# A change to a kernel

A Trainium2 kernel in Tile for eight cores. Each change is traced through the code before it is run; then its result is given, and at the end why.

## The inputs

From the reference program:

~~~python
D_MODEL = 1024
BATCH = 1
SEQ = 512
DEPTH = 2
N_EVEN = (DEPTH + 1) // 2
N_ODD = DEPTH // 2
D_FF = 2816
POOL_WINDOWS = (2, 4, 8, 16)
POOL_GROUPS = len(POOL_WINDOWS)
POOL_DIM = D_MODEL // 2
POOL_GROUP_DIM = POOL_DIM // POOL_GROUPS
MLA_HEADS = 8
QK_NOPE_DIM = D_MODEL // 16
QK_ROPE_DIM = D_MODEL // 32
QK_HEAD_DIM = QK_NOPE_DIM + QK_ROPE_DIM
V_HEAD_DIM = D_MODEL // 16
Q_LORA_RANK = 3 * D_MODEL // 8
KV_LORA_RANK = D_MODEL // 4
ROPE_THETA = 10000.0
Q_BLOCK = 128
MIX_IN_EVEN = POOL_DIM + Q_LORA_RANK + KV_LORA_RANK + QK_ROPE_DIM
MIX_OUT_EVEN = POOL_DIM + MLA_HEADS * V_HEAD_DIM
CONV_DIM = D_MODEL
CONV_WIDTH = 3
NORM_EPS = 1e-6
kernel_name = "hybrid_pool_mla_shortconv_macaron"
_drawn_inputs = setup_float32
def setup_float32(seed: int = 0) -> dict:
    key = jax.random.key(0)
    ks = iter(jax.random.split(key, 32))
    def dense(shape, fan_in):
        return jax.random.normal(next(ks), shape, jnp.float32) * (fan_in ** -0.5)
    def gain(shape):
        return 1.0 + 0.05 * jax.random.normal(next(ks), shape, jnp.float32)
    return {
        "x": jax.random.normal(next(ks), (BATCH, SEQ, D_MODEL), jnp.float32),
        "ffn1_norm": gain((DEPTH, D_MODEL)),
        "ffn1_w_gate": dense((DEPTH, D_MODEL, D_FF), D_MODEL),
        "ffn1_w_up": dense((DEPTH, D_MODEL, D_FF), D_MODEL),
        "ffn1_w_down": dense((DEPTH, D_FF, D_MODEL), D_FF),
        "mix_norm": gain((DEPTH, D_MODEL)),
        "ffn2_norm": gain((DEPTH, D_MODEL)),
        "ffn2_w_gate": dense((DEPTH, D_MODEL, D_FF), D_MODEL),
        "ffn2_w_up": dense((DEPTH, D_MODEL, D_FF), D_MODEL),
        "ffn2_w_down": dense((DEPTH, D_FF, D_MODEL), D_FF),
        "a_w_in": dense((N_EVEN, D_MODEL, MIX_IN_EVEN), D_MODEL),
        "a_q_a_norm": gain((N_EVEN, Q_LORA_RANK)),
        "a_w_q_up": dense((N_EVEN, Q_LORA_RANK, MLA_HEADS * QK_HEAD_DIM), Q_LORA_RANK),
        "a_kv_a_norm": gain((N_EVEN, KV_LORA_RANK)),
        "a_w_kv_up": dense((N_EVEN, KV_LORA_RANK, MLA_HEADS * (QK_NOPE_DIM + V_HEAD_DIM)), KV_LORA_RANK),
        "a_q_head_norm": gain((N_EVEN, QK_HEAD_DIM)),
        "a_k_head_norm": gain((N_EVEN, QK_HEAD_DIM)),
        "a_w_pool": dense((N_EVEN, POOL_GROUPS, POOL_GROUP_DIM, POOL_GROUP_DIM), POOL_GROUP_DIM),
        "a_pool_scale": gain((N_EVEN, POOL_DIM)),
        "a_w_out": dense((N_EVEN, MIX_OUT_EVEN, D_MODEL), MIX_OUT_EVEN),
        "c_w_in": dense((N_ODD, D_MODEL, 3 * CONV_DIM), D_MODEL),
        "c_conv_w": dense((N_ODD, CONV_WIDTH, CONV_DIM), CONV_WIDTH),
        "c_w_out": dense((N_ODD, CONV_DIM, D_MODEL), CONV_DIM),
    }
def setup_float32(seed=0):
    import zlib
    import numpy as np
    out = dict(_drawn_inputs(seed))
    spreads = {}
    factors = {'a_q_a_norm': 8.0,
     'a_kv_a_norm': 5.918,
     'a_q_head_norm': 8.0,
     'a_k_head_norm': 8.0,
     'ffn2_norm': 7.751,
     'a_pool_scale': 7.855}
    for name, (base, spread) in spreads.items():
        noise = np.random.default_rng([zlib.crc32(name.encode()), seed]).standard_normal(out[name].shape)
        drawn = base * np.exp(spread * noise) if base else spread * noise
        out[name] = __import__('jax').numpy.asarray(drawn.astype(out[name].dtype))
    for name, factor in factors.items():
        out[name] = (out[name] * factor).astype(out[name].dtype)
    return out
def setup_inputs():
    return {k: jnp.asarray(v).astype(jnp.bfloat16) for k, v in setup_float32(0).items()}
~~~

## The kernel

This version passes the check below.

~~~python
import numpy as np
import ml_dtypes
import concourse.bass as bass
import concourse.tile as tile
from concourse import mybir
from concourse.expressions_rust import smin
BF = mybir.dt.bfloat16
HF = mybir.dt.float16
F32 = mybir.dt.float32
I32 = mybir.dt.int32
ALU = mybir.AluOpType
ACTF = mybir.ActivationFunctionType
AX = mybir.AxisListType
G8 = [list(range(8))]
ALL = ("core_a", "core_b", "hbm")
D = 1024
S = 512
NB = 2
T = S // NB
TO = T // 8
NT = T // 128
FFS = 352
EPS = 1e-6
MT = (128, 128, 96)
def input_shard_spec():
    col = (None, None, ALL)
    return {
        "ffn1_w_gate": col, "ffn1_w_up": col, "ffn1_w_down": (None, ALL, None),
        "ffn2_w_gate": col, "ffn2_w_up": col, "ffn2_w_down": (None, ALL, None),
        "a_w_q_up": col, "a_w_kv_up": col,
        "a_w_pool": (None, ("core_a", "core_b"), None, "hbm"),
        "a_pool_scale": (None, ALL),
        "c_conv_w": col,
        "c_w_out": (None, ALL, None),
    }
def _tables():
    bf = ml_dtypes.bfloat16
    pos = np.arange(S, dtype=np.float32)
    inv = (10000.0 ** (-np.arange(0, 32, 2, dtype=np.float32) / 32)).astype(np.float32)
    ang = pos[:, None] * inv[None, :]
    cos, sin = np.cos(ang).T, np.sin(ang).T
    ct = np.ones((96, S), np.float32)
    st = np.zeros((96, S), np.float32)
    ct[64:80], ct[80:96] = cos, cos
    st[64:80], st[80:96] = -sin, sin
    ident = np.eye(128, dtype=np.float32)
    q = np.arange(128)
    mask = np.where(q[None, :] <= q[:, None], 0.0, -1e30).astype(np.float32)
    band = np.zeros((4, 128, 3, 128), np.float32)
    for g, w in enumerate((2, 4, 8, 16)):
        for to in range(128):
            for ti in range(max(0, to - w + 1), to + 1):
                band[g, ti, 0, to] += 1.0 / min(to + 1, w)
                band[g, ti, 1, to] += 1.0 / w
            band[g, to, 0, to] -= 1.0
            band[g, to, 1, to] -= 1.0
            for ti in range(to - w + 1, 0):
                band[g, 128 + ti, 2, to] += 1.0 / w
    sel = np.zeros((128, 2, 96), np.float32)
    for i in range(32):
        sel[96 + i, 0, 64 + i] = 1.0
        sel[96 + i, 1, 64 + (i + 16) % 32] = 1.0
    cc = np.zeros((128, 8), np.float32)
    cc[:, 0] = 1.0 / 96
    cc[:, 1] = EPS / 384
    cc[:, 2] = 1.0 / 256
    cc[96:, 3] = 1.0 / 96
    cb = np.concatenate([ident, mask, sel.reshape(128, 192), cc,
                         np.full((128, 128), 1.0 / D, np.float32)], axis=1)
    return (np.concatenate([ct, st], axis=1), cb.astype(bf), ident,
            band.reshape(4 * 128, 384).astype(bf))
def kernel(tc, ins, outs):
    nc = tc.nc
    out = outs[0]
    V, A, PE, P, SP = nc.vector, nc.scalar, nc.tensor, nc.gpsimd, nc.sync
    t_rot, t_cb, t_id, t_band = _tables()
    d_rot = nc.inline_tensor(t_rot, name="t_rot")
    d_cb = nc.inline_tensor(t_cb, name="t_cb")
    d_id = nc.inline_tensor(t_id, name="t_id")
    d_band = nc.inline_tensor(t_band, name="t_band")
    from contextlib import ExitStack
    with ExitStack() as es:
        const = es.enter_context(tc.sbuf_pool(name="const", bufs=1))
        wp = es.enter_context(tc.sbuf_pool(name="wp", bufs=4))
        act = es.enter_context(tc.sbuf_pool(name="act", bufs=2))
        ex = es.enter_context(tc.sbuf_pool(name="ex", bufs=2))
        ps = es.enter_context(tc.psum_pool(name="ps", bufs=2))
        warm = const.tile([128, 1], F32, name="warm")
        V.memset(warm[:], 0.0)
        A.activation(out=warm[:], in_=warm[:], func=ACTF.Tanh)
        xt = []
        cb = const.tile([128, t_cb.shape[1]], BF, name="cb")
        def load_x(i):
            t = act.tile([128, D], BF, name="xtok", bufs=4)
            SP.dma_start(out=t[:], in_=ins["x"][0, i * 128:(i + 1) * 128, :])
            xt.append(t)
        W = {}
        def load_gu(idx, after=None, pieces=2):
            l, f = divmod(idx, 2)
            n = "ffn%d" % (f + 1)
            st = 8 // pieces
            for nm in ("gate", "up"):
                w = wp.tile([128, 8, FFS], BF, name="w_" + nm)
                if after is not None:
                    V.tensor_copy(out=w[0:1, 0, 0:1], in_=after)
                src = ins[n + "_w_" + nm][l].rearrange("(k p) f -> p k f", p=128)
                for i in range(pieces):
                    SP.dma_start(out=w[:, i * st:(i + 1) * st, :], in_=src[:, i * st:(i + 1) * st, :])
                W[idx, nm] = w
        def load_d(idx, after=None):
            l, f = divmod(idx, 2)
            n = "ffn%d" % (f + 1)
            w = wp.tile([128, 3, D], BF, name="w_down")
            if after is not None:
                V.tensor_copy(out=w[0:1, 0, 0:1], in_=after)
            src = ins[n + "_w_down"][l]
            SP.dma_start(out=w[:, 0:2, :], in_=src[0:256, :].rearrange("(k p) f -> p k f", p=128))
            SP.dma_start(out=w[0:96, 2, :], in_=src[256:352, :])
            W[idx, "down"] = w
        A.dma_start(out=cb[:], in_=d_cb[:, :])
        load_x(0)
        load_x(1)
        gains_raw = const.tile([48, 128], BF, name="gains_raw")
        for j, nm in enumerate(("ffn1_norm", "mix_norm", "ffn2_norm")):
            A.dma_start(out=gains_raw[j * 16:(j + 1) * 16, :],
                        in_=ins[nm][:, :].rearrange("l (k p) -> (l k) p", p=128))
        load_gu(0)
        load_d(0)
        load_x(2)
        load_x(3)
        pid = SP.partition_id()
        xo = const.tile([TO, NB, D], BF, name="xo")
        for b in range(NB):
            SP.dma_start(out=xo[:, b, :], in_=ins["x"][0, bass.ds(pid * TO + b * T, TO), :])
        ident = cb[:, 0:128]
        identh = const.tile([128, 128], HF, name="identh")
        P.tensor_copy(out=identh[:], in_=ident)
        maskb = cb[:, 128:256]
        sel = cb[:, 256:448].rearrange("p (a b) -> p a b", a=2)
        ccol = cb[:, 448:456]
        onesm = cb[:, 456:584]
        g_ps = ps.tile([128, 48], BF, name="m")
        PE.transpose(g_ps[:], gains_raw[:], ident[0:48, 0:48])
        gains = const.tile([128, 3, 2, 8], F32, name="gains")
        V.tensor_copy(out=gains[:].rearrange("p a b c -> p (a b c)"), in_=g_ps[:])
        def gain(which, l):
            return gains[:, which, l, :]
        win = ins["a_w_in"][0].rearrange("(k p) f -> p k f", p=128)
        w_lat = const.tile([128, 8, 128], BF, name="w_lat")
        w_u = const.tile([128, 8, 128], BF, name="w_u")
        lat_off = smin(512 + pid * 128, 1184 - 128)
        SP.dma_start(out=w_lat[:], in_=win[:, :, bass.ds(lat_off, 128)])
        SP.dma_start(out=w_u[:], in_=win[:, :, bass.ds((pid // 2) * 128, 128)])
        w_q = const.tile([128, 3, 2, 96], HF, name="w_q")
        wqr = const.tile([128, 3, 96], BF, name="wqr")
        SP.dma_start(out=wqr[:], in_=ins["a_w_q_up"][0].rearrange("(k p) f -> p k f", p=128))
        w_kv = const.tile([128, 2, 160], HF, name="w_kv")
        wkr = const.tile([128, 2, 128], BF, name="wkr")
        SP.dma_start(out=wkr[:], in_=ins["a_w_kv_up"][0].rearrange("(k p) f -> p k f", p=128))
        gl = const.tile([128, 5], BF, name="gl")
        SP.dma_start(out=gl[:, 0:3], in_=ins["a_q_a_norm"][0].rearrange("(k p) -> p k", p=128), allow_slow_non_contiguous=True)
        SP.dma_start(out=gl[:, 3:5], in_=ins["a_kv_a_norm"][0].rearrange("(k p) -> p k", p=128), allow_slow_non_contiguous=True)
        gh = const.tile([96, 4], BF, name="gh")
        P.memset(gh[:], 0.0)
        for j, nm in enumerate(("a_q_head_norm", "a_k_head_norm")):
            col = ins[nm][0].rearrange("(p o) -> p o", o=1)
            SP.dma_start(out=gh[:, 2 * j:2 * j + 1], in_=col, allow_slow_non_contiguous=True)
            SP.dma_start(out=gh[64:80, 2 * j + 1:2 * j + 2], in_=col[80:96], allow_slow_non_contiguous=True)
            SP.dma_start(out=gh[80:96, 2 * j + 1:2 * j + 2], in_=col[64:80], allow_slow_non_contiguous=True)
        psc = const.tile([64, 1], BF, name="psc")
        SP.dma_start(out=psc[:], in_=ins["a_pool_scale"][0].rearrange("(p o) -> p o", o=1), allow_slow_non_contiguous=True)
        rg = const.tile([96, 4, S], F32, name="rg")
        SP.dma_start(out=rg[:, 0:2, :], in_=d_rot[:, :].rearrange("p (a s) -> p a s", a=2))
        identf = const.tile([128, 128], F32, name="identf")
        P.tensor_copy(out=identf[:], in_=ident)
        band = const.tile([128, 3, 128], BF, name="band")
        SP.dma_start(out=band[:], in_=d_band[bass.ds((pid // 2) * 128, 128), :].rearrange("p (a b) -> p a b", a=3))
        w_pool = const.tile([128, 64], BF, name="w_pool")
        SP.dma_start(out=w_pool[:], in_=ins["a_w_pool"][0, 0])
        w_out = const.tile([128, D], BF, name="w_out")
        SP.dma_start(out=w_out[0:64, :], in_=ins["a_w_out"][0, bass.ds(pid * 64, 64), :])
        SP.dma_start(out=w_out[64:128, :], in_=ins["a_w_out"][0, bass.ds(pid * 64 + 512, 64), :])
        load_gu(1)
        load_d(1)
        glf = const.tile([128, 5], F32, name="glf")
        ghf = const.tile([96, 4], F32, name="ghf")
        pscf = const.tile([64, 1], F32, name="pscf")
        xres = []
        utok = const.tile([128, 4, 64], HF, name="utok")
        kT = const.tile([96, S], HF, name="kT")
        vtok = const.tile([128, 4, 64], BF, name="vtok")
        cu = const.tile([128, S + 2], F32, name="cu")
        def prep():
            P.memset(w_q[:], 0.0)
            P.memset(w_kv[:], 0.0)
            P.memset(cu[:, 0:2], 0.0)
            P.tensor_copy(out=glf[:], in_=gl[:])
            for k in range(3):
                P.tensor_scalar(out=w_q[:, k, 0, :], in0=wqr[:, k, :], scalar1=glf[:, k:k + 1], scalar2=None, op0=ALU.mult)
            P.tensor_copy(out=w_q[:, :, 1, 64:80], in_=w_q[:, :, 0, 80:96])
            P.tensor_copy(out=w_q[:, :, 1, 80:96], in_=w_q[:, :, 0, 64:80])
            for k in range(2):
                P.tensor_scalar(out=w_kv[:, k, 0:64], in0=wkr[:, k, 0:64], scalar1=glf[:, 3 + k:4 + k], scalar2=None, op0=ALU.mult)
                P.tensor_scalar(out=w_kv[:, k, 96:160], in0=wkr[:, k, 64:128], scalar1=glf[:, 3 + k:4 + k], scalar2=None, op0=ALU.mult)
            P.tensor_copy(out=ghf[:], in_=gh[:])
            P.tensor_scalar(out=ghf[:, 0:2], in0=ghf[:, 0:2], scalar1=float(96 ** -0.5), scalar2=None, op0=ALU.mult)
            P.tensor_copy(out=pscf[:], in_=psc[:])
            for j in (1, 0):
                for c in range(2):
                    P.tensor_scalar(out=rg[:, 2 * j + c, :], in0=rg[:, c, :], scalar1=ghf[:, 2 * j + c:2 * j + c + 1], scalar2=None, op0=ALU.mult)
        CW = {}
        def load_conv():
            cin = ins["c_w_in"][0].rearrange("(k p) (j f) -> p k j f", p=128, j=3)
            cw = const.tile([128, 8, 3, 128], BF, name="cw")
            for j in range(3):
                SP.dma_start(out=cw[:, :, j, :], in_=cin[:, :, j, bass.ds(pid * 128, 128)])
            co = const.tile([128, D], BF, name="co")
            SP.dma_start(out=co[:], in_=ins["c_w_out"][0])
            cvb = const.tile([128, 3], BF, name="cvb")
            SP.dma_start(out=cvb[:], in_=ins["c_conv_w"][0].rearrange("j p -> p j"), allow_slow_non_contiguous=True)
            cv = const.tile([128, 3], F32, name="cv")
            P.tensor_copy(out=cv[:], in_=cvb[:])
            CW.update(cw=cw, co=co, cv=cv)
        def rsqrt(dst, src, shape, tag):
            y = act.tile(shape, F32, name="rq_y" + tag)
            a = act.tile(shape, F32, name="rq_a" + tag)
            ix = tuple([slice(None)] * len(shape))
            V.tensor_scalar(out=y[ix].bitcast(I32), in0=src.bitcast(I32), scalar1=-0.5, scalar2=float(0x5F111077),
                            op0=ALU.mult, op1=ALU.add)
            V.tensor_tensor(out=a[ix], in0=y[ix], in1=y[ix], op=ALU.mult)
            V.tensor_tensor(out=a[ix], in0=a[ix], in1=src, op=ALU.mult)
            V.scalar_tensor_tensor(out=a[ix], in0=a[ix], scalar=-2.2533052, in1=a[ix], op0=ALU.add, op1=ALU.mult)
            V.scalar_tensor_tensor(out=dst, in0=a[ix], scalar=2.28251879, in1=y[ix], op0=ALU.add, op1=ALU.mult)
        def a2a(b, y):
            r = ex.tile([128, 8, 8 * TO], HF, name="recv")
            with tc.collective(replica_groups=G8, shared_outs=[r[:]], sems=1, stream="s%d" % b) as cc:
                inc = cc.remote_dma_broadcast_einops(r[:], y[:].rearrange("p s c t -> p s (c t)"),
                                                     remote_sem=cc.sems[0], rearrange="R P S F -> S P R F")
                cc.wait_inc(cc.sems[0], inc, acquire=[r[:]])
            return r
        def ag(b, src, shape, name, bufs=2):
            r = ex.tile(shape, BF if name == "fin" else HF, name=name, bufs=bufs)
            with tc.collective(replica_groups=G8, shared_outs=[r[:]], sems=1, stream="s%d" % b) as cc:
                inc = cc.remote_dma_broadcast_einops(r[:], src, remote_sem=cc.sems[0], repeat="R P F -> S P R F")
                cc.wait_inc(cc.sems[0], inc, acquire=[r[:]])
            return r
        def project(b, ktiles, scale_name, cost):
            y = ex.tile([128, 8, 8, TO], HF, name="ysend")
            for cp in range(4):
                yp = ps.tile([128, 2, T], F32, name="y")
                for j in range(2):
                    c = 2 * cp + j
                    for i, (w, rhs) in enumerate(ktiles):
                        PE.matmul(yp[:, j, :], lhsT=w(c), rhs=rhs, start=i == 0, stop=i == len(ktiles) - 1)
                o = y[:, :, 2 * cp:2 * cp + 2, :].rearrange("p s c t -> p c s t")
                i_ = yp[:].rearrange("p c (s t) -> p c s t", t=TO)
                if cp % 2 == 0:
                    A.activation(out=o, in_=i_, func=ACTF.Copy)
                else:
                    V.tensor_copy(out=o, in_=i_)
                if cp < 3:
                    yield 2 * len(ktiles) * 0.134, 0.0, False
            r = a2a(b, y)
            yield 2 * len(ktiles) * 0.134, 3.4, True
            return r
        def reduce_norm(b, recv, scale, g, norm=True):
            sp = ps.tile([128, 8 * TO], F32, name="m")
            for s in range(8):
                PE.matmul(sp[:], lhsT=ident, rhs=recv[:, s, :], start=s == 0, stop=s == 7)
            x = xres[b]
            xf = x[:].rearrange("p c t -> p (c t)")
            V.scalar_tensor_tensor(out=xf, in0=sp[:], scalar=scale, in1=xf, op0=ALU.mult, op1=ALU.add)
            if not norm:
                yield 1.1, 0.6, True
                return None
            sq = act.tile([128, 8, TO], BF, name="sq")
            A.activation(out=sq[:].rearrange("p c t -> p (c t)"), in_=xf, func=ACTF.Square)
            xg = act.tile([128, 8, TO], F32, name="xg")
            V.tensor_tensor(out=xg[:], in0=x[:], in1=g.unsqueeze(2).to_broadcast([128, 8, TO]), op=ALU.mult)
            yield 1.1, 1.0, True
            mp = ps.tile([128, TO], F32, name="m")
            for c in range(8):
                PE.matmul(mp[:], lhsT=onesm, rhs=sq[:, c, :], start=c == 0, stop=c == 7)
            ms = act.tile([128, TO], F32, name="ms")
            V.tensor_scalar(out=ms[:], in0=mp[:], scalar1=EPS, scalar2=None, op0=ALU.add)
            rs = act.tile([128, TO], F32, name="rs")
            rsqrt(rs[:], ms[:], [128, TO], "n")
            hn = act.tile([128, 8, TO], HF, name="hn")
            V.tensor_tensor(out=hn[:], in0=xg[:], in1=rs[:].unsqueeze(1).to_broadcast([128, 8, TO]), op=ALU.mult)
            r = ag(b, hn[:].rearrange("p c t -> p (c t)"), [128, 8, 8 * TO], "hnall")
            yield 0.25, 3.8, False
            v = r[:].rearrange("p s (k t) -> p s k t", t=TO)
            return lambda k, lo=0, n=8: v[:, lo:lo + n, k, :]
        def ffn(b, idx, hn):
            h = act.tile([128, 3, T], BF, name="h")
            wg, wu, wd = W[idx, "gate"], W[idx, "up"], W[idx, "down"]
            for t, M in enumerate(MT):
                gp = ps.tile([128, T], F32, name="g")
                up = ps.tile([128, T], F32, name="u")
                for k in range(8):
                    PE.matmul(gp[:M], lhsT=wg[:, k, t * 128:t * 128 + M], rhs=hn(k), start=k == 0, stop=k == 7)
                yield 1.07, 0.0, False
                for k in range(8):
                    PE.matmul(up[:M], lhsT=wu[:, k, t * 128:t * 128 + M], rhs=hn(k), start=k == 0, stop=k == 7)
                th = act.tile([128, T], F32, name="th")
                A.activation(out=th[:M], in_=gp[:M], func=ACTF.Tanh, scale=0.5)
                V.scalar_tensor_tensor(out=th[:M], in0=th[:M], scalar=1.0, in1=gp[:M], op0=ALU.add, op1=ALU.mult)
                V.tensor_tensor(out=h[:M, t, :], in0=th[:M], in1=up[:M], op=ALU.mult)
                yield 1.07, 0.0 if t < 2 else 0.5, False
            kt = [(lambda c, t=t, M=M: wd[:M, t, c * 128:(c + 1) * 128], h[:M, t, :]) for t, M in enumerate(MT)]
            return (yield from project(b, kt, None, 0))
        def mixer_a(b, hn):
            lp = ps.tile([128, T], F32, name="g")
            for k in range(8):
                PE.matmul(lp[:], lhsT=w_lat[:, k, :], rhs=hn(k), start=k == 0, stop=k == 7)
            ls = act.tile([128, T], HF, name="ls")
            A.activation(out=ls[:], in_=lp[:], func=ACTF.Copy)
            L = ag(b, ls[:], [128, 8, T], "lat")
            yield 1.07, 0.0, False
            up = ps.tile([128, T], F32, name="u")
            for k in range(8):
                PE.matmul(up[:], lhsT=w_u[:, k, :], rhs=hn(k), start=k == 0, stop=k == 7)
            ut = act.tile([128, T], HF, name="ut")
            V.tensor_copy(out=ut[:], in_=up[:])
            yield 1.07, 0.4, False
            wp_ = ps.tile([128, NT, 64], F32, name="y")
            for tt in range(NT):
                PE.matmul(wp_[:, tt, :], lhsT=ut[:, tt * 128:(tt + 1) * 128], rhs=w_pool[:], start=True, stop=True)
            V.tensor_copy(out=utok[:, b * NT:(b + 1) * NT, :], in_=wp_[:])
            yield 0.1, 0.4, False
            po = ps.tile([64, T], F32, name="u")
            for tt in range(NT):
                gi = b * NT + tt
                o = po[:, tt * 128:(tt + 1) * 128]
                PE.matmul(o, lhsT=utok[:, gi, :], rhs=band[:, 0 if gi == 0 else 1, :], start=True, stop=gi == 0)
                if gi:
                    PE.matmul(o, lhsT=utok[:, gi - 1, :], rhs=band[:, 2, :], start=False, stop=True)
            cat = act.tile([128, T], BF, name="cat")
            V.tensor_scalar(out=cat[0:64, :], in0=po[:], scalar1=pscf[:], scalar2=None, op0=ALU.mult)
            yield 0.25, 1.0, False
            sqL = act.tile([128, 6, T], BF, name="sqL", bufs=1)
            V.tensor_tensor(out=sqL[:, 3:6, :], in0=L[:, 3:6, :], in1=L[:, 3:6, :], op=ALU.mult)
            A.activation(out=sqL[:, 0:3, :], in_=L[:, 0:3, :], func=ACTF.Square)
            kr = ps.tile([96, 2, T], F32, name="y")
            for j in range(2):
                PE.matmul(kr[:, 0, :], lhsT=w_kv[:, j, 0:96], rhs=L[:, 3 + j, :], start=j == 0, stop=False)
            PE.matmul(kr[:, 0, :], lhsT=sel[:, 0, :], rhs=L[:, 5, :], start=False, stop=True)
            PE.matmul(kr[:, 1, :], lhsT=sel[:, 1, :], rhs=L[:, 5, :], start=True, stop=True)
            qr = ps.tile([96, 2, T], F32, name="y")
            for j in range(2):
                for k in range(3):
                    PE.matmul(qr[:, j, :], lhsT=w_q[:, k, j, :], rhs=L[:, k, :], start=k == 0, stop=k == 2)
            vp = ps.tile([128, NT, 64], F32, name="g")
            for tt in range(NT):
                for j in range(2):
                    PE.matmul(vp[:, tt, :], lhsT=L[:, 3 + j, tt * 128:(tt + 1) * 128], rhs=w_kv[:, j, 96:160],
                              start=j == 0, stop=j == 1)
            sqk = act.tile([64, T], BF, name="sqk")
            A.activation(out=sqk[:], in_=kr[0:64, 0, :], func=ACTF.Square)
            sqq = act.tile([96, T], BF, name="sqq")
            A.activation(out=sqq[:], in_=qr[:, 0, :], func=ACTF.Square)
            bs = slice(b * T, (b + 1) * T)
            kt1 = act.tile([96, T], F32, name="kt1")
            kt2 = act.tile([96, T], F32, name="kt2", bufs=1)
            V.tensor_tensor(out=kt1[:], in0=kr[:, 0, :], in1=rg[:, 2, bs], op=ALU.mult)
            V.tensor_tensor(out=kt2[:], in0=kr[:, 1, :], in1=rg[:, 3, bs], op=ALU.mult)
            V.tensor_tensor(out=kt1[:], in0=kt1[:], in1=kt2[:], op=ALU.add)
            yield 1.5, 0.8, True
            sp = ps.tile([128, NT, 4], F32, name="m")
            for tt in range(NT):
                ts = slice(tt * 128, (tt + 1) * 128)
                for j in range(2):
                    PE.matmul(sp[:, tt, 1:2], lhsT=sqL[:, 3 + j, ts], rhs=ccol[:, 2:3], start=j == 0, stop=j == 1)
                PE.matmul(sp[:, tt, 2:3], lhsT=sqk[:, ts], rhs=ccol[0:64, 0:1], start=True, stop=True)
                PE.matmul(sp[:, tt, 3:4], lhsT=sqL[:, 5, ts], rhs=ccol[:, 3:4], start=True, stop=True)
                PE.matmul(sp[:, tt, 0:1], lhsT=sqq[:, ts], rhs=ccol[0:96, 0:1], start=True, stop=False)
                for k in range(3):
                    PE.matmul(sp[:, tt, 0:1], lhsT=sqL[:, k, ts], rhs=ccol[:, 1:2], start=False, stop=k == 2)
            st = act.tile([128, NT, 4], F32, name="st")
            V.tensor_scalar(out=st[:, :, 1:4], in0=sp[:, :, 1:4], scalar1=EPS, scalar2=None, op0=ALU.add)
            V.tensor_scalar(out=st[:, :, 0:1], in0=sp[:, :, 0:1], scalar1=EPS * EPS, scalar2=None, op0=ALU.add)
            fs = act.tile([128, NT, 2], F32, name="fs")
            rsqrt(fs[:], st[:, :, 0:2], [128, NT, 2], "c")
            kk = act.tile([128, NT, 4], F32, name="kk")
            V.tensor_tensor(out=kk[:, :, 0:1], in0=fs[:, :, 1:2], in1=fs[:, :, 1:2], op=ALU.mult)
            V.tensor_tensor(out=kk[:, :, 0:1], in0=kk[:, :, 0:1], in1=sp[:, :, 2:3], op=ALU.mult)
            V.tensor_tensor(out=kk[:, :, 0:1], in0=kk[:, :, 0:1], in1=st[:, :, 3:4], op=ALU.add)
            rsqrt(kk[:, :, 1:2], kk[:, :, 0:1], [128, NT, 1], "k")
            V.tensor_tensor(out=kk[:, :, 2:3], in0=kk[:, :, 1:2], in1=fs[:, :, 1:2], op=ALU.mult)
            kb = act.tile([128, NT, 96], F32, name="kb")
            V.tensor_copy(out=kb[:, :, 0:64], in_=kk[:, :, 2:3].to_broadcast([128, NT, 64]))
            V.tensor_copy(out=kb[:, :, 64:96], in_=kk[:, :, 1:2].to_broadcast([128, NT, 32]))
            for tt in range(NT):
                V.tensor_scalar(out=vtok[:, b * NT + tt, :], in0=vp[:, tt, :], scalar1=fs[:, tt, 1:2], scalar2=None, op0=ALU.mult)
            qt1 = act.tile([96, T], F32, name="qt1")
            qt2 = act.tile([96, T], F32, name="qt2", bufs=1)
            qT = act.tile([96, T], HF, name="qT")
            V.tensor_tensor(out=qt1[:], in0=qr[:, 0, :], in1=rg[:, 0, bs], op=ALU.mult)
            V.tensor_tensor(out=qt2[:], in0=qr[:, 1, :], in1=rg[:, 1, bs], op=ALU.mult)
            V.tensor_tensor(out=qT[:], in0=qt1[:], in1=qt2[:], op=ALU.add)
            yield 0.6, 3.0, True
            bc = ps.tile([96, NT, 128], F32, name="m")
            for tt in range(NT):
                PE.matmul(bc[:, tt, :], lhsT=kb[:, tt, :], rhs=identf[:], start=True, stop=True)
            V.tensor_tensor(out=kT[:, bs], in0=kt1[:], in1=bc[:].rearrange("p a b -> p (a b)"), op=ALU.mult)
            yield 0.5, 0.6, True
            ap_ = ps.tile([128, T], F32, name="m")
            pts = []
            for tt in range(NT):
                gi = b * NT + tt
                n = gi + 1
                sc = ps.tile([128, n * 128], F32, name="g")
                qs = qT[:, tt * 128:(tt + 1) * 128]
                PE.matmul(sc[:], lhsT=qs, rhs=kT[:, 0:n * 128], start=True, stop=False)
                PE.matmul(sc[:, gi * 128:], lhsT=ident, rhs=maskb, start=False, stop=True)
                nm = act.tile([128, 4], F32, name="nm")
                V.reduce_max(out=nm[:, 0:1], in_=sc[:], axis=AX.X)
                V.scalar_tensor_tensor(out=nm[:, 1:2], in0=nm[:, 0:1], scalar=-1.0, in1=fs[:, tt, 0:1], op0=ALU.mult, op1=ALU.mult)
                pe = act.tile([128, n * 128], BF, name="pe", bufs=3)
                A.activation(out=pe[:], in_=sc[:], func=ACTF.Exp, bias=nm[:, 1:2], scale=fs[:, tt, 0:1], accum_out=nm[:, 2:3])
                V.reciprocal(nm[:, 3:4], nm[:, 2:3])
                dg = act.tile([128, 128], BF, name="dg", bufs=3)
                V.tensor_scalar(out=dg[:], in0=ident, scalar1=nm[:, 3:4], scalar2=None, op0=ALU.mult)
                pts.append((pe, dg, n))
                yield 0.15 * n, 0.0 if tt < NT - 1 else 1.8, True
            for tt in range(NT):
                pe, dg, n = pts[tt]
                pt = ps.tile([128, n, 128], F32, name="u")
                for j in range(n):
                    PE.matmul(pt[:, j, :], lhsT=pe[:, j * 128:(j + 1) * 128], rhs=dg[:], start=True, stop=True)
                pb = act.tile([128, n, 128], BF, name="pb")
                if tt % 2:
                    V.tensor_copy(out=pb[:], in_=pt[:])
                else:
                    A.activation(out=pb[:], in_=pt[:], func=ACTF.Copy)
                pts[tt] = (pb, n)
            yield 0.4, 0.6, True
            for tt in range(NT):
                pb, n = pts[tt]
                for j in range(n):
                    PE.matmul(ap_[64:128, tt * 128:(tt + 1) * 128], lhsT=vtok[:, j, :], rhs=pb[:, j, :],
                              start=j == 0, stop=j == n - 1)
            A.activation(out=cat[64:128, :], in_=ap_[64:128, :], func=ACTF.Copy)
            yield 0.4, 0.5, True
            return (yield from project(b, [(lambda c: w_out[:, c * 128:(c + 1) * 128], cat[:])], None, 0))
        def mixer_c(b, hn):
            if b == 0:
                pass
            cw, co, cv = CW["cw"], CW["co"], CW["cv"]
            pt = []
            for j, tag in ((1, "g"), (2, "u"), (0, "g")):
                p = ps.tile([128, T], F32, name=tag)
                for k in range(8):
                    PE.matmul(p[:], lhsT=cw[:, k, j, :], rhs=hn(k), start=k == 0, stop=k == 7)
                pt.append(p)
                yield 1.07, 0.0 if j else 0.7, False
            gcs = act.tile([128, T], F32, name="gcs")
            A.activation(out=gcs[:], in_=pt[0][:], func=ACTF.Copy)
            o = 2 + b * T
            V.tensor_tensor(out=cu[:, o:o + T], in0=gcs[:], in1=pt[1][:], op=ALU.mult)
            yc = act.tile([128, T], F32, name="yc")
            V.tensor_scalar(out=yc[:], in0=cu[:, o - 2:o - 2 + T], scalar1=cv[:, 0:1], scalar2=None, op0=ALU.mult)
            V.scalar_tensor_tensor(out=yc[:], in0=cu[:, o - 1:o - 1 + T], scalar=cv[:, 1:2], in1=yc[:], op0=ALU.mult, op1=ALU.add)
            V.scalar_tensor_tensor(out=yc[:], in0=cu[:, o:o + T], scalar=cv[:, 2:3], in1=yc[:], op0=ALU.mult, op1=ALU.add)
            zc = act.tile([128, T], BF, name="zc")
            V.tensor_tensor(out=zc[:], in0=yc[:], in1=pt[2][:], op=ALU.mult)
            return (yield from project(b, [(lambda c: co[:, c * 128:(c + 1) * 128], zc[:])], None, 0))
        def start(b):
            hn0 = act.tile([128, 8, T], HF, name="hn0")
            for tt in range(NT):
                x = xt[b * NT + tt]
                junk = act.tile([128, D], BF, name="junk", bufs=1)
                ss = act.tile([128, 2], F32, name="ss")
                if tt % 2 == 0:
                    A.activation(out=junk[:], in_=x[:], func=ACTF.Square, accum_out=ss[:, 0:1])
                else:
                    V.tensor_tensor_reduce(out=junk[:], in0=x[:], in1=x[:], op0=ALU.mult, op1=ALU.add,
                                           scale=1.0, scalar=0.0, accum_out=ss[:, 0:1])
                V.tensor_scalar(out=ss[:, 0:1], in0=ss[:, 0:1], scalar1=1.0 / D, scalar2=EPS, op0=ALU.mult, op1=ALU.add)
                rsqrt(ss[:, 1:2], ss[:, 0:1], [128, 1], "s")
                dx = act.tile([128, 128], HF, name="dx")
                V.tensor_scalar(out=dx[:], in0=ident, scalar1=ss[:, 1:2], scalar2=None, op0=ALU.mult)
                for h2, tag in ((0, "u"), (1, "y")):
                    tp = ps.tile([128, 4, 128], F32, name=tag)
                    for k in range(4):
                        kk = h2 * 4 + k
                        PE.matmul(tp[:, k, :], lhsT=x[:, kk * 128:(kk + 1) * 128], rhs=dx[:], start=True, stop=True)
                    o = hn0[:, h2 * 4:h2 * 4 + 4, tt * 128:(tt + 1) * 128]
                    if h2 == 0:
                        V.tensor_tensor(out=o, in0=tp[:], in1=gain(0, 0)[:, 0:4].unsqueeze(2).to_broadcast([128, 4, 128]), op=ALU.mult)
                    else:
                        for k in range(4):
                            A.activation(out=o[:, k, :], in_=tp[:, k, :], func=ACTF.Copy, scale=gain(0, 0)[:, 4 + k:5 + k])
            yield 1.0, 0.5, False
            start2(b)
            return lambda k: hn0[:, k, :]
        def start2(b):
            op = ps.tile([128, 8, TO], BF, name="m")
            for k in range(8):
                PE.transpose(op[:, k, :], xo[:, b, k * 128:(k + 1) * 128], ident[0:TO, 0:TO])
            xr = const.tile([128, 8, TO], F32, name="xres%d" % b)
            V.tensor_copy(out=xr[:], in_=op[:])
            xres.append(xr)
        def finish(b):
            xb = act.tile([128, 8, TO], BF, name="xb")
            V.tensor_copy(out=xb[:], in_=xres[b][:])
            q = 128 // TO
            w = 8 // q
            tp = ps.tile([128, w, 128], BF, name="m")
            for k in range(8):
                PE.transpose(tp[k // w * TO:k // w * TO + TO, k % w, :], xb[:, k, :], ident, tile_position=(0, k // w * TO))
            xs = act.tile([128, w * 128], BF, name="xs")
            V.tensor_copy(out=xs[:], in_=tp[:].rearrange("p c t -> p (c t)"))
            r = ag(b, xs[:], [128, 8, w * 128], "fin", 1)
            o = out[0, b * T:(b + 1) * T, :].rearrange("(s p) d -> p s d", s=8)
            for j in range(q):
                (SP if j % 2 else A).dma_start(out=o[:, :, j * w * 128:(j + 1) * w * 128], in_=r[j * TO:(j + 1) * TO, :, :])
            yield 0.5, 2.0, True
        def block(b):
            hn = yield from start(b)
            if b == 0:
                prep()
                load_conv()
                load_gu(2)
                load_d(2)
            rc = yield from ffn(b, 0, hn)
            hn = yield from reduce_norm(b, rc, 0.25, gain(1, 0))
            rc = yield from mixer_a(b, hn)
            hn = yield from reduce_norm(b, rc, 1.0, gain(2, 0))
            rc = yield from ffn(b, 1, hn)
            if b == 0:
                load_gu(3, xres[b][0:1, 0, 0:1])
                load_d(3, xres[b][0:1, 0, 0:1])
            hn = yield from reduce_norm(b, rc, 0.25, gain(0, 1))
            rc = yield from ffn(b, 2, hn)
            hn = yield from reduce_norm(b, rc, 0.25, gain(1, 1))
            rc = yield from mixer_c(b, hn)
            hn = yield from reduce_norm(b, rc, 1.0, gain(2, 1))
            rc = yield from ffn(b, 3, hn)
            yield from reduce_norm(b, rc, 0.25, None, norm=False)
            yield from finish(b)
        with tc.manual_schedule(engines={mybir.EngineType.PE}):
            now = 0.0
            live = [[0.0, False, b, block(b)] for b in range(NB)]
            while live:
                ready = [e for e in live if e[0] <= now + 1e-9]
                if not ready:
                    now = min(e[0] for e in live)
                    continue
                e = min(ready, key=lambda e: (not e[1], e[2]))
                try:
                    cost, lat, urgent = next(e[3])
                    now += cost
                    e[0], e[1] = now + lat, urgent
                except StopIteration:
                    live.remove(e)
~~~

## The check

Each version is built for the chip and then run in the instruction-level simulator with its race detector on. The run must end, and the outputs must be finite and agree with the reference within bounds. A version can fail by a data race, a semaphore race, a deadlock, NaN or inf, wrong values, a read of memory that it has not written, or a refusal by the build. The simulator fills memory that was never written with NaN and refuses most reads of bytes that still belong to an earlier tile. Tile gives a tile its slot at its first write; tiles of one tag take their slots in the order in which the code first writes them, while other ready work may be reordered; a deadlock over slots is found when the kernel is built.

## Change 1, to the kernel above

~~~diff
--- before.py
+++ after.py
@@ -15,7 +15,7 @@
 ALL = ("core_a", "core_b", "hbm")
 D = 1024
 S = 512
-NB = 2
+NB = 4
 T = S // NB
 TO = T // 8
 NT = T // 128
@@ -502,19 +502,22 @@
             V.tensor_copy(out=xr[:], in_=op[:])
             xres.append(xr)
         def finish(b):
-            xb = act.tile([128, 8, TO], BF, name="xb")
-            V.tensor_copy(out=xb[:], in_=xres[b][:])
-            q = 128 // TO
+            TP = max(TO, 32)
+            xb = act.tile([128, 8, TP], BF, name="xb")
+            if TP > TO:
+                V.memset(xb[:], 0.0)
+            V.tensor_copy(out=xb[:, :, 0:TO], in_=xres[b][:])
+            q = 128 // TP
             w = 8 // q
             tp = ps.tile([128, w, 128], BF, name="m")
             for k in range(8):
-                PE.transpose(tp[k // w * TO:k // w * TO + TO, k % w, :], xb[:, k, :], ident, tile_position=(0, k // w * TO))
+                PE.transpose(tp[k // w * TP:k // w * TP + TP, k % w, :], xb[:, k, :], ident, tile_position=(0, k // w * TP))
             xs = act.tile([128, w * 128], BF, name="xs")
             V.tensor_copy(out=xs[:], in_=tp[:].rearrange("p c t -> p (c t)"))
             r = ag(b, xs[:], [128, 8, w * 128], "fin", 1)
             o = out[0, b * T:(b + 1) * T, :].rearrange("(s p) d -> p s d", s=8)
             for j in range(q):
-                (SP if j % 2 else A).dma_start(out=o[:, :, j * w * 128:(j + 1) * w * 128], in_=r[j * TO:(j + 1) * TO, :, :])
+                (SP if j % 2 else A).dma_start(out=o[:, :, j * w * 128:(j + 1) * w * 128], in_=r[j * TP:j * TP + TO, :, :])
             yield 0.5, 2.0, True
         def block(b):
             hn = yield from start(b)
~~~

### Trace

1. The diff, in order.
   - `NB = 4`: T = 128, TO = 16, NT = 1. It touches `xo`, `xres%d`, `hn0`, all tiles sized by T, streams `s0`..`s3`, and the number of generators in `live`.
   - `finish`: `TP = max(TO, 32)` = 32, `xb` becomes [128, 8, 32] with a memset, q = 4, w = 2, and the output DMA takes rows `j*TP : j*TP+TO`.

2. Is `finish` sound? `V.memset(xb[:], 0.0)` precedes the copy into `xb[:, :, 0:16]`, so columns 16 to 31 hold zeros. For k = 0, 1 the transposes write partitions 0–31; for k = 2, 3, 32–63; for k = 7, 96–127 at column block 1. All 128 × 256 elements of `tp` are therefore written before `V.tensor_copy(out=xs...)`. Each start partition is a quadrant start, which matches the Trainium skill's rule that the output's start partition is the column tile. The output DMA reads partitions 0–15, 32–47, 64–79 and 96–111, with columns `j*256`. This part closes.

3. Do the shapes hold for TO = 16? `xo` is [16, 4, 1024] and loads rows `pid*16 + b*128`; four loads cover b = 0..3. `xt` has four tiles under `bufs=4`, one per block. The largest PSUM tiles, `tp` [128, 4, 128] F32 and `sc` and `pt` at n = 4, are 2048 bytes, one bank each. Four tags times two make eight banks. `xo` grows by 4 KiB while the T-sized tiles halve, so space is no concern.

4. Does a later block read an earlier block's state too soon? `utok[:, gi - 1, :]`, `kT[:, 0:n * 128]`, `vtok[:, j, :]` and `cu[:, o - 2:...]` need block b−1 emitted first. The key `(not e[1], e[2])` favours low b, and likely keeps 0, 1, 2, 3 in order at those points.

5. Which tags live across yields, with two slots and now four blocks? `hnall` is taken by `ag(...)` in `reduce_norm` (default `bufs=2`) and read by every gate and up matmul of `ffn`, across six yields. With two generators at most two are live. With four, a third can be written before the first is read out. PE's order is fixed by `manual_schedule(engines={PE})`, so the question is whether PE reaches a read of a third `hnall` before the last reads of both earlier ones.

6. The loop by hand, as (time `now` after the step; ready time of that block).
   - b0 start (1.0; 1.5), b1 start (2.0; 2.5). Then b0 runs the six steps of `ffn` to 8.42. After one step of b1 (9.49), b0 projects to 12.7 and is urgent at 16.1.
   - b0 emits its first `hnall` at 19.40, then b2 starts (20.40), so `hn0` of b2 follows every read of `hn0` of b0. The third tile there is safe.
   - b0's latent and u matmuls end at 25.76, so that `hnall` is free. b1 emits its `hnall` at 30.67 and finishes reading at 37.05.
   - b3 starts at 40.12, after b1's `hn0` was read.
   - b0 emits another at 51.59, b2 its first at 54.81. b0's `ffn(0,1)` reads its tile out by 62.57, b2's mixer by 68.73. Still two.
   - b0 emits at 72.25 (read out by 85.0), b1 at 73.67 (read out by 96.8).
   - b0 emits for `mixer_c` at 97.05, read out at 104.28.

7. The next stretch.
   - b1 emits `hnall` for `ffn(1, 2)` at 106.73, ready at 110.53. Call it H1.
   - b2 emits `hnall` for `ffn(2, 1)` at 107.78, ready at 111.58. Call it H2. Both slots are now owned.
   - b0 finishes `project` of `mixer_c` at 108.05, urgent at 111.45. b3, stalled in its first project, finishes at 109.66, urgent at 113.06.
   - b1 issues gate 0 at 111.60. b0 runs its reduction (112.70; 113.70). b1 issues up 0 at 113.77.
   - b0 emits `hnall` for `ffn(0, 3)` at 114.02, ready at 117.82. Call it H3.
   - b3 reduces (115.12), b1 issues gate 1 (116.19), b3 emits its own `hnall` (116.44), b1 issues up 1 (117.51) and gate 2 (118.58).
   - At 118.58 b0 is ready and not urgent, and so is b1. The lower index wins: `ffn(0, 3)` issues gate 0, reading H3.

8. Can H3 have a slot at that point? H1 still has a reader: the `up` matmuls of t = 2 in `ffn(1, 2)`, on PE behind b0's gate 0. H2 has no PE read issued at all; b2's come later again. So H3's remote write waits for H1 or H2 to be released, each release waits for a later PE matmul, and PE stands at a matmul that waits for H3. Reordering on V, A or the DMA queues does not change this, since PE's order is fixed and `hnall` slots go in code order.

9. Is the timing margin only rounding? After 110.53 b1 needs 6 × 1.07 = 6.42, and b0 and b3 insert 1.1 + 0.25 + 1.1 + 0.25 = 2.7, giving 119.65. b0 returns at 117.82. b1's last step would be picked at 118.58, so the margin is about 0.8. These numbers are constants in the yields, so the order is the same on every build.

10. Other tags briefly. `y` held by `kr` and `qr` is freed by V and A work that needs no later PE step. `vp` in `g` waits for the `sp` matmuls, but the step that falls between at 32.17 is an `up` in tag `u`, so nothing jams there. Whether streams `s2` and `s3` are limited, the Trainium skill does not say.

11. Weighing. The rewritten `finish` is consistent. The fault is four live blocks over a two-slot `hnall`: PE is ordered to read a third tile before either earlier one is released. That cycle is fixed by the schedule and should be found while slots are assigned at build time. Forecast: a deadlock, before any value can be wrong.

Verdict before the run: it deadlocks (chance of passing: 5 in 100).

### Result

The version deadlocked.

~~~text
concourse.bass_interp.DeadlockException: Deadlock detected!
Tile xb_3509 (needed by I-3510, InstMemset from kernel.py::508) is waiting for a slot of tag 'xb' (without tag= or offset=, a tile's tag is its name) of pool 'act' (bufs=2); all of that tag's slots are held by xb_2337, xb_2938.
Tile ysend_1803 (needed by I-1811, InstActivation from kernel.py::258) is waiting for a slot of tag 'ysend' (without tag= or offset=, a tile's tag is its name) of pool 'ex' (bufs=2); all of that tag's slots are held by ysend_1471, ysend_1677.
Tile y_1820 (needed by I-1821, InstMatmult from kernel.py::254) is waiting for a slot of tag 'y' (without tag= or offset=, a tile's tag is its name) of pool 'ps' (bufs=2); all of that tag's slots are held by y_1804, y_1812.
Tile recv_1987 (needed by I-1988, InstRemoteDMABroadcastHostgenTriggerAnt from kernel.py::236) is waiting for a slot of tag 'recv' (without tag= or offset=, a tile's tag is its name) of pool 'ex' (bufs=2); all of that tag's slots are held by recv_1836, recv_1849.
If the tiles on a line above must be live at the same time, raise bufs= for their tag or give some of them another tag.
Core 0, ins I-1822, InstMatmult from kernel.py::254 deadlocked waiting for instruction I-1821, InstMatmult from kernel.py::254 to start in instruction I-1822
Core 0, ins I-1823, InstMatmult from kernel.py::254 deadlocked waiting for instruction I-1822, InstMatmult from kernel.py::254 to start in instruction I-1823
Core 0, ins I-1827, InstActivation from kernel.py::258 deadlocked waiting for instruction I-1826, InstMatmult from kernel.py::254 to complete in instruction I-1827
Core 0, ins I-1827, InstActivation from kernel.py::258 deadlocked waiting for instruction I-1823, InstMatmult from kernel.py::254 to complete in instruction I-1827
Core 0, ins I-1829, InstMatmult from kernel.py::254 deadlocked waiting for instruction I-1821, InstMatmult from /opt
~~~

## Trying a fix

The slots of `ysend`, not of `hnall`, jam first. Recounting the yields from step 6: b3 issues two `project` steps, ending at 75.53, and stalls holding ysend_1471. b2 issues two, ending at 88.74 and 97.32, holding ysend_1677. b1's `ffn(1, 1)` then issues four consecutive steps. I-1811, evacuating y_1804, needs ysend_1803 and has no slot; y_1812 stays full too, so PE stops at I-1821 for y_1820. The matmuls that would complete either older `ysend` lie behind it. The `xb` and `recv` lines are waits behind this; the message is cut after its last core line. `NB = 4` set it off, through four generators in `live`. A repair must bound unfinished blocks by two-slot tags, `hnall` included. Larger counts cannot serve PSUM, whose eight banks are taken, so the loop is patched.

~~~diff
--- before.py
+++ after.py
@@ -545,5 +545,6 @@
         with tc.manual_schedule(engines={mybir.EngineType.PE}):
             now = 0.0
-            live = [[0.0, False, b, block(b)] for b in range(NB)]
+            waiting = list(range(2, NB))
+            live = [[0.0, False, b, block(b)] for b in range(2)]
             while live:
                 ready = [e for e in live if e[0] <= now + 1e-9]
@@ -558,2 +559,5 @@
                 except StopIteration:
                     live.remove(e)
+                    if waiting:
+                        nb = waiting.pop(0)
+                        live.append([now, False, nb, block(nb)])
~~~

With two unfinished blocks, each holds at most one `ysend`, `hnall`, `h` or `recv` across a yield, so PE never needs a third. All four blocks still run, b2 after b0 ends and b3 after b1. Block order keeps `kT`, `utok`, `cu` and `xres` written before they are read. No memory is added. What remains is the untried rest of the change: TO = 16, four streams, n = 4 filling one bank, and the padded `finish`. None shows a fault, so passing is likely. Chance of passing: 85 in 100.

The patched version passed the check.

The run confirms that two live blocks fit the two-slot tags; it was not made on a chip. The patch cures the fault with more order than needed, giving up the overlap of four blocks. "A repair must bound unfinished blocks" is too strong: more `ysend` slots would let y_1804 and y_1812 drain. "n = 4 filling one bank" was not new either: the passing kernel reaches gi = 3. The message is cut inside its last core line, not after it. No hunk of change 1 ran alone.

## Why change 1 failed

`manual_schedule` fixes PE's order, so a block parked at a yield keeps the slot of every tile that its later PE steps must still fill or read, until PE comes back to it. PE may therefore be given work that waits for a tile, directly or through another engine, only if a slot for that tile comes free without any later PE work. `project` leaves `ysend` open over four steps, and the key `(not e[1], e[2])` can park a block between any two of them. Before the change two generators could leave at most two `ysend` tiles open, the number that `bufs=2` gives.

On a chip. The build stops while the instructions are being ordered, so no program exists and nothing reaches a chip.

The trace in hindsight. It reached a deadlock by a wrong cause. The mechanism in steps 5, 8 and 9 (two slots, more blocks than slots, fixed PE order) is the right kind, but step 11 blames `hnall`, which the message does not name, and PE stops in a `project` around 99 on the yield clock, before 118.58. Step 7 noted b3 "stalled in its first project" without counting its open `ysend`. Step 10 weighed tag `y` only for `kr` and `qr` and passed over the `y` tiles of `project`, which cannot drain without a `ysend`. Whether the `hnall` cycle would also close was not run: the patched version keeps two slots but has at most two live blocks. The doubt in step 10 over streams `s2` and `s3` is settled only so far as the patched version uses all four streams and passes, with no more than two blocks live at once.

To carry over. When a change raises the number of interleaved generators under a fixed engine order, count for every tag the tiles left open when a block is parked at a yield, send buffers included, and compare with `bufs`. A count above `bufs` deadlocks where the work that would free a slot lies behind work that waits for one.
